# A change to a kernel

A Trainium2 kernel in raw Bass. Each change is traced through the code before it is run; then its result is given, and at the end why.

## The inputs

From the reference program:

~~~python
D_MODEL = 2048
BATCH = 1
SEQ = 512
DEPTH = 1
GRID_W = 64
CTX_LEN = 256
HEAD_DIM = 128
A_Q_HEADS = 6
A_KV_HEADS = 2
B_Q_HEADS = 6
B_KV_HEADS = 2
CONV_CH = D_MODEL - (A_Q_HEADS + B_Q_HEADS) * HEAD_DIM
CONV_WIDTH = 3
WINDOW = 128
Q_BLOCK = 128
ROPE_BASE = 10000.0
ROPE_PAIRS = HEAD_DIM // 4
NORM_EPS = 1e-6
NEG_INF = -1e30
ATTN_SCALE = HEAD_DIM ** -0.5
FFN_HIDDEN = ((8 * D_MODEL + 3 * 256 - 1) // (3 * 256)) * 256
KV_W_A = A_KV_HEADS * HEAD_DIM
KV_W_B = B_KV_HEADS * HEAD_DIM
OFF_AK = 0
OFF_AV = OFF_AK + KV_W_A
OFF_BK = OFF_AV + KV_W_A
OFF_BV = OFF_BK + KV_W_B
KV_COLS = OFF_BV + KV_W_B
OFF_AQ = KV_COLS
OFF_BQ = OFF_AQ + A_Q_HEADS * HEAD_DIM
OFF_CONV = OFF_BQ + B_Q_HEADS * HEAD_DIM
IN_COLS = OFF_CONV + 3 * CONV_CH
N_MOD = 6
kernel_name = "hybrid_parallel_groups_dit_block"
_drawn_inputs = setup_inputs
def setup_inputs(seed: int = 0) -> dict:
    key = jax.random.key(seed)
    ks = jax.random.split(key, 20)
    f32 = jnp.float32
    D, F, L = D_MODEL, FFN_HIDDEN, DEPTH
    def nrm(k, shape, scale):
        return jax.random.normal(k, shape, f32) * scale
    return {
        "x": nrm(ks[0], (BATCH, SEQ, D), 1.0),
        "c": nrm(ks[1], (BATCH, D), 1.0),
        "ctx": nrm(ks[2], (BATCH, CTX_LEN, D), 1.0),
        "c_ctx": nrm(ks[3], (D,), 1.0),
        "w_ada": nrm(ks[4], (L, D, N_MOD * D), D ** -0.5),
        "b_ada": nrm(ks[5], (L, N_MOD * D), 0.01),
        "g_mix_pre": 1.0 + nrm(ks[6], (L, D), 0.02),
        "g_mix_post": 1.0 + nrm(ks[7], (L, D), 0.02),
        "g_ffn_pre": 1.0 + nrm(ks[8], (L, D), 0.02),
        "g_ffn_post": 1.0 + nrm(ks[9], (L, D), 0.02),
        "w_in": nrm(ks[10], (L, D, IN_COLS), D ** -0.5),
        "q_norm": 1.0 + nrm(ks[11], (L, HEAD_DIM), 0.02),
        "k_norm": 1.0 + nrm(ks[12], (L, HEAD_DIM), 0.02),
        "sink": nrm(ks[13], (L, B_Q_HEADS), 1.0),
        "conv_w": nrm(ks[14], (L, CONV_WIDTH, CONV_CH), CONV_WIDTH ** -0.5),
        "w_out": nrm(ks[15], (L, D, D), D ** -0.5),
        "w_gate": nrm(ks[16], (L, D, F), D ** -0.5),
        "w_up": nrm(ks[17], (L, D, F), D ** -0.5),
        "w_down": nrm(ks[18], (L, F, D), F ** -0.5),
    }
def setup_inputs(seed=0):
    import zlib
    import numpy as np
    out = dict(_drawn_inputs(seed))
    spreads = {}
    factors = {'b_ada': 3.278,
     'g_mix_pre': 3.392,
     'g_mix_post': 4.75,
     'g_ffn_pre': 4.723,
     'g_ffn_post': 58.927,
     'q_norm': 35.022,
     'k_norm': 102.883,
     'sink': 8.0}
    for name, (base, spread) in spreads.items():
        noise = np.random.default_rng([zlib.crc32(name.encode()), seed]).standard_normal(out[name].shape)
        drawn = base * np.exp(spread * noise) if base else spread * noise
        out[name] = __import__('jax').numpy.asarray(drawn.astype(out[name].dtype))
    for name, factor in factors.items():
        out[name] = (out[name] * factor).astype(out[name].dtype)
    return out
~~~

## The kernel

This version passes the check below. Parts that the changes do not touch are left out, as marked.

~~~python
from contextlib import ExitStack
import concourse.bass as bass
from concourse import mybir
ALU = mybir.AluOpType
ACT = mybir.ActivationFunctionType
AX = mybir.AxisListType
F32 = mybir.dt.float32
F32R = mybir.dt.float32r
P = 128
D = 2048
KC = D // P
SEQ = 512
CTX = 256
TOK = SEQ + CTX
NQB = SEQ // P
HEADS = 12
# ... lines 17 to 19 left out
EPS = 1e-6
NEG = -1e30
SCALE = float(P) ** -0.5
UCOLS = 256
UCH = 4
# ... lines 25 to 31 stand in the diff
U_IN = ADA0_UNITS
# ... lines 33 to 40 stand in the diff
R_H = BASE
R_C = R_H + 65536
R_QKV = R_C + 32768
R_STAGE = R_QKV + 49152
R_WHI = R_STAGE + 16384
R_WLO = R_WHI + 16384
R_ACC = R_WLO + 16384
R_SMALL = R_ACC + 4096
def slot_in(u):
# ... lines 50 to 59 stand in the diff
def ffn_fills(slot):
    return ADA0_UNITS // 4 + (2 * (IN_JOBS + OUT_JOBS) if slot < 2 else 0)
def key_window(i):
    h, n = divmod(i, NQB)
    if h < A_HEADS:
        return 0, SEQ
    lo, hi = max(n - 1, 0), min(n + 2, NQB)
    return P * lo, P * (hi - lo)
def hybrid_block(nc, a, out):
    ctx = ExitStack()
    def sb(name, shape, at, dt=F32):
        return nc.alloc_sbuf_tensor_at(name, shape, dt, offset=at)
    def sem(name):
        return ctx.enter_context(nc.semaphore(name))
    with ctx:
        PS = ctx.enter_context(nc.psum_tensor("PS", [P, 8, 512], F32))
        psf = PS[:, :, :].rearrange("p b n -> p (b n)")
        xtok = sb("xtok", [P, 6, D], R_H)
        junk = sb("junk", [P, D], R_H + 49152)
        row4 = sb("row4", [4, 1024], R_H + 57344)
        hhi = sb("hhi", [P, KC, SEQ], R_H, F32R)
        hlo = sb("hlo", [P, KC, SEQ], R_H + 32768, F32R)
        tsq = sb("tsq", [P, 2, SEQ], R_H)
        fsum = sb("fsum", [P, SEQ], R_H + 4096)
        otok = sb("otok", [P, NQB, D], R_H + 32768)
        chi = sb("chi", [P, KC, CTX], R_C, F32R)
        clo = sb("clo", [P, KC, CTX], R_C + 16384, F32R)
# ... lines 87 to 95 stand in the diff
        xT = sb("xT", [P, KC, TOK], R_QKV)
        qT = sb("qT", [P, HEADS, SEQ], R_QKV)
        kT = sb("kT", [P, 4, TOK], R_QKV + 24576)
        vv = sb("vv", [P, 6, 512], R_QKV + 36864)
        ktmp = sb("ktmp", [P, 8, TOK], R_QKV)
        xtok2 = sb("xtok2", [P, NQB, D], R_QKV)
        grow = sb("grow", [P, D], R_QKV + 32768)
        h2t = sb("h2t", [P, 3, SEQ], R_QKV + 32768)
        diag = sb("diag", [P, KC, P], R_QKV + 40960)
        facc = sb("facc", [P, KC, SEQ], R_QKV)
        hidhi = sb("hidhi", [P, 4, SEQ], R_QKV + 32768, F32R)
        hidlo = sb("hidlo", [P, 4, SEQ], R_QKV + 40960, F32R)
        stage = sb("stage", [P, RING, UNIT], R_STAGE)
        whi = sb("whi", [P, RING, UNIT], R_WHI, F32R)
        wlo = sb("wlo", [P, RING, UNIT], R_WLO, F32R)
        rows = sb("rows", [P, 2, P], R_ACC)
        acc = sb("acc", [P, 1024], R_ACC)
        sg = sb("sg", [P, 2, SEQ], R_ACC)
        at = [R_SMALL]
        def small(name, shape, dt=F32):
# ... lines 116 to 118 left out
            t = sb(name, shape, at[0], dt)
# ... lines 120 to 122 left out
        ones = small("ones", [P, P])
        prob.append(sb("prob2", [P, TOK], at[0]))
# ... lines 125 to 133 left out
        modc = small("modc", [P, 96])
# ... lines 135 to 156 left out
        v_in = a["w_in"].rearrange("(k p) n -> p k n", p=P)
# ... lines 158 to 167 left out
        stage_in = [sem(f"stage_in{s}") for s in range(RING)]
# ... lines 169 to 175 left out
        lo_ready = sem("lo_ready")
        unit_used = sem("unit_used")
# ... lines 178 to 189 left out
        ada_sum = sem("ada_sum")
        mod_add = sem("mod_add")
        bank_act = sem("bank_act")
# ... lines 193 to 197 left out
        qswap = sem("qswap")
        qsq_made = sem("qsq_made")
        qsum = sem("qsum")
        qdone = sem("qdone")
        zdone = sem("zdone")
        conv_y = sem("conv_y")
# ... lines 204 to 213 left out
        o_hi = sem("o_hi")
        o_lo = sem("o_lo")
# ... lines 216 to 245 left out
        def _(sp):
            def w_load(slot, src):
                sp.dma_start(stage[:, slot, :].rearrange("p (k n) -> p k n", k=UCH), src).then_inc(stage_in[slot], 16)
            for b in range(4):
                for k in range(KC):
                    u = 16 * b + k
                    if u >= RING:
                        sp.wait_ge(lo_ready, u - RING + 1)
                    sp.dma_start(stage[:, u % RING, :], v_ada[:, k, 1024 * b:1024 * b + 1024])\
                        .then_inc(stage_in[u % RING], 16)
            for q in range(2):
                sp.wait_ge(lo_ready, U_IN - 3 + q)
                w_load(q, v_in[:, 4 * q:4 * q + 4, 0:UCOLS])
# ... lines 259 to 268 stand in the diff
                    src = v_out[:, k:k + UCH, bass.ds(j * UCOLS, UCOLS)]
                    sp.wait_ge(lo_ready, U_OUT - 1 + q + 4 * j)
                    w_load(q % 2, src)
            sp.wait_ge(lo_ready, U_FFN)
            sp.wait_ge(ada_used, 128)
            def ffn_loads(g):
                r = 0
                for pair in range(2):
                    for w in (v_gate, v_up):
                        for q in range(4):
                            sp.wait_ge(lo_ready, U_FFN - 3 + r + GROUP_UNITS * g)
                            w_load(r % RING, w[:, 4 * q:4 * q + 4, bass.ds(512 * g + UCOLS * pair, UCOLS)])
                            r += 1
                for d in range(8):
                    sp.wait_ge(lo_ready, U_FFN - 3 + r + GROUP_UNITS * g)
                    w_load(r % RING, v_down[:, bass.ds(4 * g, 4), UCOLS * d:UCOLS * d + UCOLS])
                    r += 1
            with sp.Fori(0, GROUPS) as g:
                ffn_loads(g)
            for t in range(NQB):
                sp.wait_ge(o_made, 2 * t + 2)
                sp.dma_start(o_tok[:, t, :], otok[:, t, :]).then_inc(stored, 16)
            sp.wait_ge(stored, 16 * NQB)
        @block.gpsimd
        def _(pool):
            nc.gpsimd.memset(ones[:], 1.0).then_inc(setup, 1)
            nc.gpsimd.memset(silp[:, :].bitcast(F32), 0.0).then_inc(setup, 1)
            pool.wait_ge(lo_ready, ADA0_UNITS)
            for k in range(KC):
# ... lines 298 to 305 left out
            pool.wait_ge(x1_done, NQB)
            nc.gpsimd.memset(facc[:, :, :].rearrange("p c n -> p (c n)"), 0.0).then_inc(facc_zero, 1)
        @block.scalar
        def _(act):
            def copy_(dst, src):
                return nc.scalar.activation(dst, src, ACT.Copy)
            def split_hi(u, slot, count):
                act.wait_ge(stage_in[slot], 16 * count)
                act.wait_ge(unit_used, u - RING + 1)
                copy_(whi[:, u % RING, :], stage[:, slot, :]).then_inc(hi_ready, 1)
            def sqrt_(use, dst, src):
                act.wait_ge(rms, RSQRT_STEPS * use + 1)
                nc.scalar.activation(dst, src, ACT.Sqrt).then_inc(rms, 1)
            ld = lambda dst, src: act.dma_start(dst, src).then_inc(const_in, 16)
# ... lines 320 to 343 left out
            def keep_row(b):
                act.wait_ge(unit_used, 16 * b + 16)
                if b:
                    act.wait_ge(row_turned, b)
                copy_(row4[:, :], psf[0:4, 1024 * (b % 2):1024 * (b % 2) + 1024]).then_inc(row_kept, 1)
# ... lines 349 to 353 left out
            for u in range(ADA0_UNITS):
                act.wait_ge(stage_in[u % RING], 16 * (u // RING + 1))
                if u >= RING:
                    act.wait_ge(unit_used, u - RING + 1)
                copy_(whi[:, u % RING, :], stage[:, u % RING, :]).then_inc(hi_ready, 1)
# ... lines 359 to 375 left out
            for j in range(KC):
                act.wait_ge(h_t, 2 * j + 1)
                copy_(hhi[:, j, :], xT[:, j, 0:SEQ]).then_inc(h_hi, 1)
                act.wait_ge(h_t, 2 * j + 2)
                copy_(chi[:, j, :], xT[:, j, SEQ:TOK]).then_inc(h_hi, 1)
            def swap(dst, src, done):
                for s in range(4):
                    act.dma_start(dst[32 * (s ^ 1):32 * (s ^ 1) + 32, :], src[32 * s:32 * s + 32, :])\
                        .then_inc(done, 16)
            def k_job(b):
                act.wait_ge(unit_used, U_IN + 8 * b + 4)
                if b:
                    act.wait_ge(kdone, 2)
                else:
                    act.wait_ge(h_lo, 2 * KC)
                copy_(ktmp[:, 0, 0:SEQ], PS[:, 0, :]).then_inc(bank_act, 1)
                copy_(ktmp[:, 0:2, SEQ:TOK], PS[:, 2, :].rearrange("p (s n) -> p s n", s=2)).then_inc(bank_act, 1)
                act.wait_ge(bank_act, 4 * b + 2)
                swap(ktmp[:, 7, 0:SEQ], ktmp[:, 0, 0:SEQ], kswap)
                if b == 0:
                    nc.scalar.activation(ktmp[:, 2, :], ktmp[:, 0, :], ACT.Square).then_inc(ksq, 1)
                    act.wait_ge(bank_dve, 1)
                    nc.scalar.activation(ktmp[:, 3, :], ktmp[:, 1, :], ACT.Square).then_inc(ksq, 1)
            def k_swap_second(b):
                act.wait_ge(bank_dve, 2 * b + 1)
                act.wait_ge(kdone, 2 * b + 1)
                swap(ktmp[:, 7, 0:SEQ], ktmp[:, 1, 0:SEQ], kswap)
            def v_job(b):
                act.wait_ge(unit_used, U_IN + 8 * b + 8)
# ... lines 405 to 431 stand in the diff
                    k_job(0)
                if e == U_IN + 6:
                    sqrt_(1, ktmp[:, 5, :], ktmp[:, 4, :])
                if e == U_IN + 7:
                    k_swap_second(0)
                if e == U_IN + 8:
                    v_job(0)
                    sqrt_(2, ktmp[:, 5, :], ktmp[:, 4, :])
                if e == U_IN + 12:
                    k_job(1)
                if e == U_IN + 14:
# ... lines 443 to 450 stand in the diff
            act.wait_ge(unit_used, U_OUT)
            for c in range(4):
                act.wait_ge(conv_y, c + 1)
                copy_(hhi[:, 12 + c, :], gpre[:, c, :]).then_inc(o_hi, 1)
            def exp_item(i):
                h = i // NQB
# ... lines 457 to 459 left out
                if i == 2:
                    act.wait_ge(qdone, HEADS)
# ... lines 462 to 466 left out
                if h >= A_HEADS:
                    nc.scalar.activation(esink[:, i:i + 1], sinkc[:, h - A_HEADS:h - A_HEADS + 1], ACT.Exp,
                                         bias=nb[:, i:i + 1]).then_inc(es_done, 1)
            def keep_pt(i):
# ... lines 471 to 476 stand in the diff
                      psf[:, 2048 + lo:2048 + lo + w].rearrange("p (k n) -> p k n", n=P)).then_inc(pt_lat, 1)
            def keep_o_hi(h):
                act.wait_ge(o_done, h + 1)
                copy_(hhi[:, h, :], PS[:, 6 + h % 2, :]).then_inc(o_hi, 1)
            for i in range(4 * HEADS + LAG):
                if i < 4 * HEADS:
                    exp_item(i)
                if i >= LAG:
                    keep_pt(i - LAG)
                if i % 4 == 3 and i > 4:
                    keep_o_hi(i // 4 - 1)
            keep_o_hi(HEADS - 1)
            for t in range(NQB):
                act.dma_start(xtok2[:, t, :], a["x"][P * t:P * t + P, :]).then_inc(x2_in, 16)
            def y_squares(j):
                for t in range(NQB):
                    act.wait_ge(bank_dve, 4 + 2 * j + t // 2 + 1)
                    if j or t:
                        act.wait_ge(y_sq, NQB * j + t)
                    nc.scalar.activation(ysq[:], ytok[:, t, UCOLS * j:UCOLS * j + UCOLS], ACT.Square,
                                         accum_out=yss[:, t, j:j + 1]).then_inc(y_sq, 1)
            def keep_gate_row(c):
                act.wait_ge(g_row, c + 1)
                copy_(grow[:, 512 * c:512 * c + 512], PS[:, 6 + c % 2, :]).then_inc(g_kept, 1)
            for u in range(U_OUT + 4, U_FFN + 4):
# ... lines 502 to 504 left out
                else:
                    act.wait_ge(stage_in[u - U_FFN], 16 * (ffn_fills(u - U_FFN) + 1))
                    act.wait_ge(unit_used, e)
                    copy_(whi[:, u % RING, :], stage[:, u - U_FFN, :]).then_inc(hi_ready, 1)
# ... lines 509 to 521 left out
            for j in range(KC):
# ... lines 523 to 528 left out
                copy_(hhi[:, j, :], h2t[:, j % 3, :]).then_inc(h2_hi, 1)
            def squares(d):
                act.wait_ge(unit_used, U_END - 8)
                for j in (2 * d, 2 * d + 1):
# ... lines 533 to 535 left out
                    nc.scalar.activation(tsq[:, j % 2, :], facc[:, j, :], ACT.Square).then_inc(f_sq, 1)
# ... lines 537 to 539 left out
            def keep_f(c):
                act.wait_ge(f_turned, c + 1)
                for t in range(2):
                    copy_(facc_tok[:, c, t, :], PS[:, 4 + t, :]).then_inc(f_kept_act, 1)
            def ffn(g, last):
                for r in range(GROUP_UNITS):
                    def silu(half):
                        act.wait_ge(unit_used, U_FFN + 1 + r + GROUP_UNITS * g)
# ... lines 548 to 550 left out
                    def upper(half):
                        for s in range(2):
                            act.wait_ge(hid_done, 4 * g + 2 * half + s + 1)
                            copy_(hidhi[:, 2 * half + s, :], sg[:, s, :]).then_inc(hid_hi, 1)
# ... lines 555 to 562 left out
                    if not (last and r >= GROUP_UNITS - RING):
                        act.wait_ge(stage_in[r % RING], 16 * (ffn_fills(r % RING) + r // RING + 2) + 96 * g)
                        act.wait_ge(unit_used, U_FFN + 1 + r + GROUP_UNITS * g)
                        copy_(whi[:, r % RING, :], stage[:, r % RING, :]).then_inc(hi_ready, 1)
# ... lines 567 to 571 left out
        def _(dve):
# ... lines 573 to 577 left out
            def split_lo(u, slot):
                dve.wait_ge(hi_ready, u + 1)
                nc.vector.tensor_tensor(wlo[:, u % RING, :], stage[:, slot, :], whi[:, u % RING, :].bitcast(F32),
                                        ALU.subtract).then_inc(lo_ready, 1)
            def rsqrt_head(use, dst, sums, n):
                nc.vector.tensor_scalar(dst, sums, 1.0 / n, EPS, ALU.mult, ALU.add).then_inc(rms, 1)
# ... lines 584 to 625 left out
            nc.vector.tensor_tensor(modc[:, 0:32], msum[:, :, 0], bA[:, 0:32], ALU.add).then_inc(mods, 1)
            nc.vector.tensor_tensor(modx[:, :], msum[:, :, 1], bA[:, 0:32], ALU.add).then_inc(mods, 1)
            dve.wait_ge(mods, 2)
            nc.vector.scalar_tensor_tensor(gain[:, 0, :], modc[:, 16:32], 1.0, g_mix_pre, ALU.add, ALU.mult)\
# ... lines 630 to 634 left out
            def h_full(j):
                nc.vector.tensor_scalar(xT[:, j, 0:SEQ], xT[:, j, 0:SEQ], gain[:, 0, j:j + 1], modc[:, j:j + 1],
# ... lines 637 to 641 left out
            split_lo(U_IN + 2, 0)
            split_lo(U_IN + 3, 1)
            for j in range(KC):
                if j + 2 < KC:
                    h_full(j + 2)
                dve.wait_ge(h_hi, 2 * j + 1)
                nc.vector.tensor_tensor(hlo[:, j, :], xT[:, j, 0:SEQ], hhi[:, j, :].bitcast(F32), ALU.subtract)\
                    .then_inc(h_lo, 1)
                dve.wait_ge(h_hi, 2 * j + 2)
                nc.vector.tensor_tensor(clo[:, j, :], xT[:, j, SEQ:TOK], chi[:, j, :].bitcast(F32), ALU.subtract)\
                    .then_inc(h_lo, 1)
            seen = [0]
            def ada_step():
                n = seen[0]
# ... lines 656 to 662 stand in the diff
                    dve.wait_ge(ada_used, n)
                if k == 0:
                    nc.vector.tensor_scalar(acc[:], w, sil[:, k:k + 1], None, ALU.mult).then_inc(ada_used, 1)
# ... lines 666 to 674 stand in the diff
                nc.vector.tensor_copy(ktmp[:, 1, 0:SEQ], PS[:, 1, :]).then_inc(bank_dve, 1)
            def k_mean(s):
                dve.wait_ge(kstat, s + 1)
                rsqrt_head(1 + s, ktmp[:, 4, :], psf[:, 3072:3072 + TOK], P)
            def k_finish(b, s):
                raw, part, res = ktmp[:, s, :], ktmp[:, 7, 0:SEQ], kT[:, 2 * b + s, :]
                dve.wait_ge(bank_dve, 2 * b + 1)
                dve.wait_ge(bank_act, 4 * b + 2)
# ... lines 683 to 693 left out
                    link(nc.vector.tensor_tensor(part, part, sinT[:], ALU.mult))
                    link(nc.vector.tensor_tensor(res[:, 0:SEQ], raw[:, 0:SEQ], cosT[:], ALU.mult))
                    link(nc.vector.tensor_copy(res[:, SEQ:TOK], raw[:, SEQ:TOK]))
                    nc.vector.tensor_tensor(res[:, 0:SEQ], res[:, 0:SEQ], part, ALU.add).then_inc(kdone, 1)
            def v_job(b):
# ... lines 699 to 708 stand in the diff
                        link(nc.vector.scalar_tensor_tensor(part, part, qgs, sinT[:], ALU.mult, ALU.mult))
                        link(nc.vector.scalar_tensor_tensor(res, raw, qg, cosT[:], ALU.mult, ALU.mult))
                    else:
                        link(nc.vector.tensor_tensor(part, part, sinT[:], ALU.mult))
# ... lines 713 to 727 stand in the diff
                link(nc.vector.tensor_scalar(y, zpad[:, c, 0:SEQ], tap(0, c), None, ALU.mult))
                link(nc.vector.scalar_tensor_tensor(y, zpad[:, c, 1:SEQ + 1], tap(1, c), y, ALU.mult, ALU.add))
                link(nc.vector.scalar_tensor_tensor(y, zpad[:, c, 2:SEQ + 2], tap(2, c), y, ALU.mult, ALU.add))
                nc.vector.tensor_tensor(y, y, gpost[:, c, :], ALU.mult).then_inc(conv_y, 1)
            for u in range(U_IN + 4, U_OUT + 4):
                e = u - 3
                if e == U_IN + 4:
                    k_job(0)
                if e == U_IN + 6:
                    k_mean(0)
                if e == U_IN + 7:
                    k_finish(0, 0)
                    k_mean(1)
                if e == U_IN + 8:
                    v_job(0)
                if e == U_IN + 9:
                    k_finish(0, 1)
                if e == U_IN + 12:
                    k_job(1)
                if e == U_IN + 14:
                    k_finish(1, 0)
                if e == U_IN + 15:
# ... lines 750 to 756 stand in the diff
                    rsqrt_head(3, qss[:, 0, :], PS[:, 7, 0:24], P)
# ... lines 758 to 783 stand in the diff
                s0 = 1024 * (i % 2)
                lo, w = key_window(i)
                dve.wait_ge(s_done, i + 1)
                if h >= A_HEADS:
                    if n > 0:
                        left = psf[:, s0 + 512 - w:s0 + 512 - w + P]
                        link(nc.vector.tensor_tensor(left, left, maskl[:], ALU.add))
                    if n < NQB - 1:
# ... lines 792 to 802 left out
            def normalise(i):
                h = i // NQB
                lo, w = key_window(i)
                dve.wait_ge(p_done, i + 1)
                if h >= A_HEADS:
                    dve.wait_ge(es_done, i - NQB * A_HEADS + 1)
# ... lines 809 to 812 left out
            def keep_pt(i):
                h, n = divmod(i, NQB)
                dve.wait_ge(pt_turned, i + 1)
                if h >= 2:
                    dve.wait_ge(o_done, h - 1)
                nc.vector.tensor_copy(pt[:, h % 2, 4:6, P * n:P * n + P],
                                      PS[:, 5, 0:CTX].rearrange("p (k n) -> p k n", n=P)).then_inc(pt_ctx, 1)
            def keep_o_lo(h):
# ... lines 821 to 833 stand in the diff
            def gate_diag():
                dve.wait_ge(mod_add, 2)
                nc.vector.tensor_tensor(gain[:, 2, :], modc[:, 32:48], g_mix_post, ALU.mult).then_inc(mods, 1)
                dve.wait_ge(mods, 5)
                for k in range(KC):
# ... lines 839 to 841 left out
            def y_job(j):
                dve.wait_ge(unit_used, U_OUT + 4 * j + 4)
                for s in range(2):
                    nc.vector.tensor_copy(ytok[:, 2 * s:2 * s + 2, UCOLS * j:UCOLS * j + UCOLS],
                                          PS[:, 2 * (j % 3) + s, :].rearrange("p (t n) -> p t n", t=2))\
                        .then_inc(bank_dve, 1)
            def y_gate(j):
                dve.wait_ge(y_sq, NQB * j + NQB)
                dve.wait_ge(g_kept, j // 2 + 1)
                y = ytok[:, :, UCOLS * j:UCOLS * j + UCOLS]
                g = grow[:, UCOLS * j:UCOLS * j + UCOLS].unsqueeze(1).broadcast_to([P, NQB, UCOLS])
                nc.vector.tensor_tensor(y, y, g, ALU.mult).then_inc(y_gated, 1)
            gate_diag()
            for u in range(U_OUT + 4, U_FFN + 4):
# ... lines 856 to 860 left out
                for _ in range(ada_steps(u)):
                    ada_step()
# ... lines 863 to 865 left out
            dve.wait_ge(mod_add, 8)
            nc.vector.scalar_tensor_tensor(gain[:, 3, :], modc[:, 64:80], 1.0, g_ffn_pre, ALU.add, ALU.mult)\
                .then_inc(mods, 1)
            nc.vector.tensor_tensor(gain[:, 4, :], modc[:, 80:96], g_ffn_post, ALU.mult).then_inc(mods, 1)
# ... lines 870 to 874 left out
            dve.wait_ge(x2_in, 16 * NQB)
# ... lines 876 to 878 left out
            dve.wait_ge(x1_sq, NQB)
# ... lines 880 to 903 left out
            def ffn(g, last):
                for r in range(GROUP_UNITS):
                    if r in (7, 15):
                        half = r // 8
                        dve.wait_ge(unit_used, U_FFN + 1 + r + GROUP_UNITS * g)
# ... lines 909 to 917 left out
                    if r >= 16:
                        d = r - 16
                        dve.wait_ge(unit_used, U_FFN + 1 + r + GROUP_UNITS * g)
# ... lines 921 to 928 left out
                    if not (last and r >= GROUP_UNITS - RING):
                        dve.wait_ge(hi_ready, U_FFN + RING + 1 + r + GROUP_UNITS * g)
                        nc.vector.tensor_tensor(wlo[:, r % RING, :], stage[:, r % RING, :],
                                                whi[:, r % RING, :].bitcast(F32), ALU.subtract).then_inc(lo_ready, 1)
# ... lines 933 to 952 left out
        def _(pe):
            mm = nc.tensor.matmul
# ... lines 955 to 966 left out
            def turn_rows(b):
                pe.wait_ge(row_kept, b + 1)
                for q in range(8):
                    n = 4 * (8 * b + q)
                    last = nc.tensor.transpose(PS[:, 6, n:n + 4], row4[:, P * q:P * q + P], ident[0:4, 0:4])
                last.then_inc(row_turned, 1)
            pe.wait_ge(silp_ready, 2)
            for u in range(ADA0_UNITS):
                b, k = divmod(u, KC)
                if k == 0 and b >= 2:
                    pe.wait_ge(row_kept, b - 1)
                pe.wait_ge(lo_ready, u + 1)
                c4 = silp[:, 4 * k:4 * k + P]
                for s in range(2):
                    mm(PS[:, 2 * (b % 2) + s, :], c4, whi[:, u % RING, 512 * s:512 * s + 512],
                       start=(k == 0), stop=False)
                    last = mm(PS[:, 2 * (b % 2) + s, :], c4, wlo[:, u % RING, 512 * s:512 * s + 512],
                              start=False, stop=(k == KC - 1))
                last.then_inc(unit_used, 1)
                if 24 <= u < 48:
# ... lines 987 to 991 left out
                    for i in range(4):
                        n = P * (4 * c + i)
                        last = nc.tensor.transpose(PS[:, 4 + g % 2, P * i:P * i + P], xtok[:, t, n:n + P], ident[:])
                    last.then_inc(x_turned, 1)
# ... lines 996 to 1006 stand in the diff
                    u = U_IN + 8 * b + q
                    pe.wait_ge(lo_ready, u + 1)
                    for i in range(UCH):
                        k = UCH * q + i
                        if first:
                            pe.wait_ge(h_lo, 2 * k + 2)
                        for s in range(2):
                            w = wt(u % RING, i, s)
                            three(PS[:, s, :], w, (hhi[:, k, :], hlo[:, k, :]), k == 0, k == KC - 1)
                            last = three(PS[:, 2, CTX * s:CTX * s + CTX], w, (chi[:, k, :], clo[:, k, :]),
                                         (k, s) == (0, 0), (k, s) == (KC - 1, 1))
                    last.then_inc(unit_used, 1)
            def k_sum(s):
# ... lines 1020 to 1022 left out
                mm(PS[:, 6, :], ones[:], ktmp[:, 2 + s, 0:SEQ], start=True, stop=True)
                mm(PS[:, 7, 0:CTX], ones[:], ktmp[:, 2 + s, SEQ:TOK], start=True, stop=True).then_inc(kstat, 1)
            def v_units(b):
                for q in range(4):
                    u = U_IN + 8 * b + 4 + q
                    pe.wait_ge(lo_ready, u + 1)
                    for i in range(UCH):
                        k = UCH * q + i
                        w = (whi[:, u % RING, UCOLS * i:UCOLS * i + UCOLS],
                             wlo[:, u % RING, UCOLS * i:UCOLS * i + UCOLS])
                        for t in range(6):
                            if t < 4:
                                x = (hhi[:, k, P * t:P * t + P], hlo[:, k, P * t:P * t + P])
                            else:
                                x = (chi[:, k, P * (t - 4):P * (t - 3)], clo[:, k, P * (t - 4):P * (t - 3)])
                            last = three(PS[:, 3 + t // 2, UCOLS * (t % 2):UCOLS * (t % 2) + UCOLS], x, w,
                                         k == 0 and t % 2 == 0, k == KC - 1 and t % 2 == 1)
# ... lines 1040 to 1050 stand in the diff
            k_units(0, True)
            v_units(0)
            banks_empty(2, 1)
            k_units(1, False)
            banks_empty(4, 2)
            v_units(1)
            banks_empty(8, 4)
            def product(banks, slot, q, first, last_, x=(hhi, hlo), chunk_ready=None):
                for i in range(UCH):
# ... lines 1060 to 1062 left out
                    for s in range(2):
                        last = three(PS[:, banks + s, :], wt(slot, i, s), (x[0][:, k, :], x[1][:, k, :]),
                                     first and i == 0, last_ and i == UCH - 1)
                return last
            def q_sum(j):
                pe.wait_ge(qsq_made, 2 * j + 2)
                for s in range(2):
                    for n in range(NQB):
                        c = NQB * (2 * j + s) + n
                        last = mm(PS[:, 7, c:c + 1], qsq[:, s, P * n:P * n + P], ones[:, 0:1], start=True, stop=True)
                last.then_inc(qsum, 1)
            def q_units(i3, sums):
                for r in range(3):
# ... lines 1076 to 1093 stand in the diff
                kv = h // GROUP
                lo, w = key_window(i)
                if n == 0:
                    pe.wait_ge(qdone, h + 1)
                if i >= 2:
# ... lines 1099 to 1101 left out
                mm(psf[:, s0 + 512 - w:s0 + 512], qb, kT[:, kv, lo:lo + w], start=True, stop=True)
                mm(psf[:, s0 + 512:s0 + TOK], qb, kT[:, kv, SEQ:TOK], start=True, stop=True).then_inc(s_done, 1)
            def turn(i):
                lo, w = key_window(i)
                pe.wait_ge(pn_done, i + 1)
# ... lines 1107 to 1112 stand in the diff
                for k in range(2):
                    last = nc.tensor.transpose(PS[:, 5, P * k:P * k + P], prob[i % 3][:, 512 + P * k:640 + P * k], ident[:])
                last.then_inc(pt_turned, 1)
            def values(h):
                kv = h // GROUP
# ... lines 1118 to 1124 stand in the diff
                mm(o, vv[:, 4, P * kv:P * kv + P], pt[:, h % 2, 4, :], start=True, stop=False)
                mm(o, vv[:, 5, P * kv:P * kv + P], pt[:, h % 2, 5, :], start=False, stop=False)
                for k in range(4):
                    q0, q1 = (0, SEQ) if h < A_HEADS else (P * max(k - 1, 0), P * min(k + 2, NQB))
                    last = mm(o[:, q0:q1], vv[:, k, P * kv:P * kv + P], pt[:, h % 2, k, q0:q1], start=False,
                              stop=(k == 3))
                last.then_inc(o_done, 1)
            def out_unit(banks, q):
                k0 = UCH * OUT_ORDER[q]
                for i in range(UCH):
                    k = k0 + i
                    w = (whi[:, q, UCOLS * i:UCOLS * i + UCOLS], wlo[:, q, UCOLS * i:UCOLS * i + UCOLS])
                    for t in range(NQB):
                        o = (hhi[:, k, P * t:P * t + P], hlo[:, k, P * t:P * t + P])
                        last = three(PS[:, banks + t // 2, UCOLS * (t % 2):UCOLS * (t % 2) + UCOLS], o, w,
                                     (q, i, t % 2) == (0, 0, 0), (q, i, t % 2) == (3, UCH - 1, 1))
                last.then_inc(unit_used, 1)
            def first_out_unit(q, chunks):
                pe.wait_ge(lo_ready, U_OUT + 1 + q)
                pe.wait_ge(o_lo, chunks)
                out_unit(0, q)
            def gate_row(c):
# ... lines 1147 to 1149 left out
                for i in range(4):
                    last = mm(PS[:, 6 + c % 2, P * i:P * i + P], ones[:], diag[:, 4 * c + i, :], start=True, stop=True)
                last.then_inc(g_row, 1)
            for i in range(4 * HEADS + LAG):
# ... lines 1154 to 1157 left out
                if i == 4 * HEADS + 1:
                    pe.wait_ge(p_done, 4 * HEADS)
# ... lines 1160 to 1171 left out
            pe.wait_ge(pt_lat, 4 * HEADS)
            pe.wait_ge(pt_ctx, 4 * HEADS)
            with pe.Fori(0, 2) as i3:
                for r in range(3):
                    if r == 2:
                        pe.wait_ge(bank_dve, 4 + 2 + 6 * i3)
                    for q in range(4):
                        pe.wait_ge(lo_ready, U_OUT + 5 + 4 * r + q + 12 * i3)
# ... lines 1180 to 1182 left out
            for q in range(4):
                pe.wait_ge(lo_ready, U_FFN - 3 + q)
                out_unit(2, q)
            def turn_x1(j):
                if j >= 2:
                    pe.wait_ge(h2_t, j - 1)
                for t in range(NQB):
                    last = mm(PS[:, 4 + j % 2, P * t:P * t + P], ytok[:, t, P * j:P * j + P], diag[:, t, :],
                              start=True, stop=True)
                last.then_inc(h2_turned, 1)
# ... lines 1193 to 1196 left out
            pe.wait_ge(x1_diag, NQB)
            turn_x1(0)
            turn_x1(1)
            def turn_f(c):
# ... lines 1201 to 1204 left out
                for t in range(NQB):
                    for i in range(4):
                        last = nc.tensor.transpose(PS[:, 4 + t, P * i:P * i + P],
                                                   facc[:, 4 * c + i, P * t:P * t + P], ident[:])
                last.then_inc(f_turned, 1)
            def ffn(g, first=False, last=False):
                r = 0
                for job in range(4):
                    if job < 2:
                        if not first:
                            pe.wait_ge(facc_done, 16 * g - 2 + 2 * job)
# ... lines 1216 to 1219 left out
                    for q in range(4):
                        pe.wait_ge(lo_ready, U_FFN + 1 + r + GROUP_UNITS * g)
                        product(2 * (job % 2), r % RING, q, q == 0, q == 3, (hhi, hlo),
                                h2_chunk if first and job == 0 else None).then_inc(unit_used, 1)
                        r += 1
                for d in range(8):
# ... lines 1226 to 1229 left out
                    pe.wait_ge(lo_ready, U_FFN + 1 + r + GROUP_UNITS * g)
                    product(2 * (d % 2), r % RING, 0, True, True, (hidhi, hidlo),
                            (lambda i: pe.wait_ge(hid_lo, 1 + i + 4 * g)) if d == 0 else None).then_inc(unit_used, 1)
# ... lines 1233 to 1241 left out
            pe.wait_ge(f_sqsum, KC)
            for t in range(NQB):
                last = mm(PS[:, 0, t:t + 1], fsum[:, P * t:P * t + P], ones[:, 0:1], start=True, stop=True)
            last.then_inc(f_stat, 1)
# ... lines 1246 to 1283 left out
~~~

## The check

Each version is built for the chip and then run in the instruction-level simulator with its race detector on. The run must end, and the outputs must be finite and agree with the reference within bounds. A version can fail by a data race, a semaphore race, a deadlock, NaN or inf, wrong values, a read of memory that it has not written, or a refusal by the build. The simulator fills memory that was never written with NaN and refuses most reads of bytes that still belong to an earlier tile.

## Change 1, to the kernel above

~~~diff
--- before.py
+++ after.py
@@ -25,7 +25,10 @@
 UNIT = UCH * UCOLS
 RING = 4
 ADA0_UNITS = 64
-IN_JOBS = 16
+KV_JOBS = 4
+CONV_JOBS = 6
+Q_JOBS = 6
+IN_JOBS = KV_JOBS + CONV_JOBS + Q_JOBS
 OUT_JOBS = 8
 GROUPS = FFN // (4 * P)
 GROUP_UNITS = 24
@@ -33,8 +36,10 @@
 U_OUT = U_IN + 4 * IN_JOBS
 U_FFN = U_OUT + 4 * OUT_JOBS
 U_END = U_FFN + GROUPS * GROUP_UNITS
-U_Q = U_IN + 16
+U_C = U_IN + 4 * KV_JOBS
+U_Q = U_C + 4 * CONV_JOBS
 RSQRT_STEPS = 7
+ADA_ITEM = 4
 LAG = 2
 OUT_ORDER = (0, 3, 1, 2)
 BASE = 16512
@@ -50,10 +55,10 @@
     v = u - U_IN
     return v % 2, ADA0_UNITS // 4 + v // 2 + 1
 def ada_steps(u):
-    if u < U_Q:
-        return (3, 3, 2)[(u - U_IN - RING) % 3]
+    if u < U_C:
+        return (1, 1, 2)[(u - U_IN - RING) % 3]
     if u < U_OUT:
-        return (2, 1, 1, 1, 2, 1, 1, 1, 2, 1, 1, 2)[(u - U_Q) % 12]
+        return (2, 1, 1, 1, 2, 1, 1, 1, 2, 1, 1, 2)[(u - U_C) % 12]
     if U_OUT + 5 <= u < U_OUT + 29:
         return (2, 1, 1)[(u - U_OUT - 5) % 3]
     return 0
@@ -87,9 +92,9 @@
         qraw = sb("qraw", [P, 2, SEQ], R_C)
         qsq = sb("qsq", [P, 2, SEQ], R_C + 4096)
         qsw = sb("qsw", [P, 2, SEQ], R_C + 8192)
-        gpre = sb("gpre", [P, 4, SEQ], R_C)
-        gpost = sb("gpost", [P, 4, SEQ], R_C + 8192)
-        zpad = sb("zpad", [P, 4, SEQ + 2], R_C + 16384)
+        gpre = sb("gpre", [P, 4, SEQ], R_C + 12288)
+        gpost = sb("gpost", [P, 4, SEQ], R_C)
+        zpad = sb("zpad", [P, 4, SEQ + 2], R_C + 20480)
         pt = sb("pt", [P, 2, 6, SEQ], R_C)
         prob = [sb(f"prob{n}", [P, TOK], R_C + 24576 + 3072 * n) for n in range(2)]
         ytok = sb("ytok", [P, NQB, D], R_C)
@@ -259,10 +264,12 @@
             for q in (2, 3):
                 sp.wait_ge(lo_ready, U_IN + q - 1)
                 w_load(q % 2, v_in[:, 4 * q:4 * q + 4, 0:UCOLS])
-            with sp.Fori(1, IN_JOBS) as j:
-                for q in range(4):
-                    sp.wait_ge(lo_ready, U_IN - 1 + q + 4 * j)
-                    w_load(q % 2, v_in[:, 4 * q:4 * q + 4, bass.ds(j * UCOLS, UCOLS)])
+            for start, end, job in ((1, KV_JOBS, 1), (KV_JOBS + Q_JOBS, IN_JOBS, KV_JOBS),
+                                    (KV_JOBS, KV_JOBS + Q_JOBS, KV_JOBS + CONV_JOBS)):
+                with sp.Fori(start, end) as j:
+                    for q in range(4):
+                        sp.wait_ge(lo_ready, U_IN - 1 + q + 4 * (job - start) + 4 * j)
+                        w_load(q % 2, v_in[:, 4 * q:4 * q + 4, bass.ds(j * UCOLS, UCOLS)])
             with sp.Fori(0, OUT_JOBS) as j:
                 for q in range(4):
                     k = UCH * OUT_ORDER[q]
@@ -405,27 +412,31 @@
                 for t in (0, 4):
                     copy_(vv[:, t:t + 2, UCOLS * b:UCOLS * b + UCOLS],
                           PS[:, 3 + t // 2, :].rearrange("p (t n) -> p t n", t=2)).then_inc(bank_act, 1)
+            def conv_job(j):
+                act.wait_ge(unit_used, U_C + 4 * j + 4)
+                if j == 4:
+                    act.wait_ge(zdone, 2)
+                for s in range(2):
+                    c = 2 * (j % 2) + s
+                    dst = (gpre[:, c, :], gpost[:, c, :], zpad[:, c, 1:SEQ + 1])[j // 2]
+                    copy_(dst, PS[:, 2 * (j % 3) + s, :]).then_inc(bank_act, 1)
             def q_job(j):
                 act.wait_ge(unit_used, U_Q + 4 * j + 4)
                 if j == 0:
                     act.wait_ge(kdone, 4)
-                if 0 < j <= 6:
+                    act.wait_ge(conv_y, 4)
+                else:
                     act.wait_ge(qdone, 2 * j)
-                if j <= 5:
+                for s in range(2):
+                    copy_(qraw[:, s, :], PS[:, 2 * (j % 3) + s, :]).then_inc(bank_act, 1)
+                act.wait_ge(bank_act, 20 + 2 * j + 2)
+                for s in range(2):
+                    swap(qsw[:, s, :], qraw[:, s, :], qswap)
+                if j < 3:
+                    if j:
+                        act.wait_ge(qsum, j)
                     for s in range(2):
-                        copy_(qraw[:, s, :], PS[:, 2 * (j % 3) + s, :]).then_inc(bank_act, 1)
-                    act.wait_ge(bank_act, 8 + 2 * j + 2)
-                    for s in range(2):
-                        swap(qsw[:, s, :], qraw[:, s, :], qswap)
-                    if j < 3:
-                        if j:
-                            act.wait_ge(qsum, j)
-                        for s in range(2):
-                            nc.scalar.activation(qsq[:, s, :], qraw[:, s, :], ACT.Square).then_inc(qsq_made, 1)
-                else:
-                    dst = gpre if j < 8 else gpost
-                    for s in range(2):
-                        copy_(dst[:, 2 * (j % 2) + s, :], PS[:, 2 * (j % 3) + s, :]).then_inc(bank_act, 1)
+                        nc.scalar.activation(qsq[:, s, :], qraw[:, s, :], ACT.Square).then_inc(qsq_made, 1)
             for u in range(U_IN + 4, U_OUT + 4):
                 e = u - 3
                 if e == U_IN + 4:
@@ -443,8 +454,12 @@
                     k_swap_second(1)
                 if e == U_IN + 16:
                     v_job(1)
-                if e > U_Q and (e - U_Q) % 4 == 0 and (e - U_Q) // 4 - 1 < 10:
-                    q_job((e - U_Q) // 4 - 1)
+                if e > U_C and (e - U_C) % 4 == 0:
+                    j = (e - U_C) // 4 - 1
+                    if j < CONV_JOBS:
+                        conv_job(j)
+                    else:
+                        q_job(j - CONV_JOBS)
                 if e == U_Q + 16:
                     sqrt_(3, qss[:, 1, :], qss[:, 0, :])
                 split_hi(u, *slot_in(u))
@@ -471,6 +486,8 @@
                 h, n = divmod(i, NQB)
                 lo, w = key_window(i)
                 act.wait_ge(pt_turned, i + 1)
+                if i == NQB:
+                    act.wait_ge(o_lo, 4)
                 if h >= 2:
                     act.wait_ge(o_done, h - 1)
                 copy_(pt[:, h % 2, lo // P:(lo + w) // P, P * n:P * n + P],
@@ -656,7 +673,7 @@
                 b, k = divmod(n, KC)
                 seen[0] += 1
                 w = stage[:, 2 + n % 2, :]
-                if k == 0 and b not in (0, 6):
+                if k == 0 and b not in (0, 5, 6):
                     mod_block(b - 1)
                 dve.wait_ge(ada_in[n % 2], 16 * (n // 2 + 1))
                 if n:
@@ -666,9 +683,9 @@
                 else:
                     nc.vector.scalar_tensor_tensor(acc[:], w, sil[:, k:k + 1], acc[:], ALU.mult, ALU.add)\
                         .then_inc(ada_used, 1)
-            def mod_block(b):
+            def mod_block(b, sums=PS[:, 6, 0:8]):
                 dve.wait_ge(ada_sum, b + 1)
-                nc.vector.tensor_tensor(modc[:, 32 + 8 * b:40 + 8 * b], PS[:, 6, 0:8],
+                nc.vector.tensor_tensor(modc[:, 32 + 8 * b:40 + 8 * b], sums,
                                         bA[:, 32 + 8 * b:40 + 8 * b], ALU.add).then_inc(mod_add, 1)
             def k_job(b):
                 dve.wait_ge(unit_used, U_IN + 8 * b + 4)
@@ -699,10 +716,10 @@
                 dve.wait_ge(unit_used, U_IN + 8 * b + 8)
                 nc.vector.tensor_copy(vv[:, 2:4, UCOLS * b:UCOLS * b + UCOLS],
                                       PS[:, 4, :].rearrange("p (t n) -> p t n", t=2)).then_inc(bank_dve, 1)
-            def q_finish(j):
-                for s in range(2):
+            def q_finish(j, heads=(0, 1)):
+                for s in heads:
                     h = 2 * j + s
-                    dve.wait_ge(bank_act, 8 + 2 * j + 2)
+                    dve.wait_ge(bank_act, 20 + 2 * j + 2)
                     dve.wait_ge(qswap, 128 * j + 128)
                     part, res, raw = qsw[:, s, :], qT[:, h, :], qraw[:, s, :]
                     if h < A_HEADS:
@@ -713,15 +730,11 @@
                         link(nc.vector.tensor_tensor(res, raw, cosT[:], ALU.mult))
                     nc.vector.tensor_tensor(res, res, part, ALU.add).then_inc(qdone, 1)
             def z_job(j):
-                dve.wait_ge(unit_used, U_Q + 4 * j + 4)
-                if j == 10:
-                    dve.wait_ge(bank_act, 8 + 20)
-                    for s in (0, SEQ + 1):
-                        nc.vector.memset(zpad[:, :, s:s + 1], 0.0).then_inc(zdone, 1)
                 for s in range(2):
-                    c = 2 * (j - 10) + s
-                    nc.vector.tensor_tensor(zpad[:, c, 1:SEQ + 1], PS[:, 2 * (j % 3) + s, :], gpre[:, c, :],
-                                            ALU.mult).then_inc(zdone, 1)
+                    c = 2 * (j - 4) + s
+                    dve.wait_ge(bank_act, 8 + 2 * j + s + 1)
+                    z = zpad[:, c, 1:SEQ + 1]
+                    nc.vector.tensor_tensor(z, z, gpre[:, c, :], ALU.mult).then_inc(zdone, 1)
             def conv(c):
                 dve.wait_ge(zdone, 3 + c)
                 y = gpre[:, c, :]
@@ -750,7 +763,11 @@
                     k_finish(1, 1)
                 if e == U_IN + 16:
                     v_job(1)
-                if (e - U_Q) % 4 == 1 and 0 <= (e - U_Q) // 4 - 1 < 6:
+                if e == U_C:
+                    dve.wait_ge(unit_used, U_C)
+                    for s in (0, SEQ + 1):
+                        nc.vector.memset(zpad[:, :, s:s + 1], 0.0).then_inc(zdone, 1)
+                if e > U_Q + 1 and (e - U_Q) % 4 == 1:
                     q_finish((e - U_Q) // 4 - 1)
                 if e == U_Q + 15:
                     dve.wait_ge(qsum, 3)
@@ -758,26 +775,23 @@
                 if e == U_Q + 18:
                     rsqrt_tail(3, qss[:, 0, :], qss[:, 1, :], qss[:, 2, :])
                     link(nc.vector.tensor_scalar(qss[:, 3, :], qss[:, 1, :], SCALE, None, ALU.mult))
-                if e == U_Q + 44:
-                    z_job(10)
-                if e == U_Q + 46:
+                if e == U_C + 20:
+                    z_job(4)
+                if e == U_C + 21:
                     conv(0)
-                if e == U_Q + 47:
+                if e == U_C + 22:
                     conv(1)
-                if e == U_Q + 48:
-                    z_job(11)
+                if e == U_C + 24:
+                    z_job(5)
+                if e == U_C + 25:
+                    conv(2)
+                if e == U_C + 26:
+                    conv(3)
                 for _ in range(ada_steps(u)):
                     ada_step()
                 if u == U_OUT + 2:
-                    mod_block(5)
+                    mod_block(4)
                 split_lo(u, slot_in(u)[0])
-            conv(2)
-            conv(3)
-            for c in range(4):
-                dve.wait_ge(o_hi, c + 1)
-                dve.wait_ge(conv_y, c + 1)
-                nc.vector.tensor_tensor(hlo[:, 12 + c, :], gpre[:, c, :], hhi[:, 12 + c, :].bitcast(F32),
-                                        ALU.subtract).then_inc(o_lo, 1)
             dve.wait_ge(mask_in, 32)
             def row_max(i):
                 h, n = divmod(i, NQB)
@@ -821,13 +835,28 @@
                 dve.wait_ge(o_hi, 4 + h + 1)
                 nc.vector.tensor_tensor(hlo[:, h, :], PS[:, 6 + h % 2, :], hhi[:, h, :].bitcast(F32), ALU.subtract)\
                     .then_inc(o_lo, 1)
+            def keep_conv_lo(c):
+                dve.wait_ge(o_hi, c + 1)
+                dve.wait_ge(conv_y, c + 1)
+                nc.vector.tensor_tensor(hlo[:, 12 + c, :], gpre[:, c, :], hhi[:, 12 + c, :].bitcast(F32),
+                                        ALU.subtract).then_inc(o_lo, 1)
             for i in range(4 * HEADS + LAG):
                 if i < 4 * HEADS:
                     row_max(i)
                 if 1 <= i <= 4 * HEADS:
                     normalise(i - 1)
+                if i < 2:
+                    q_finish(Q_JOBS - 1, (i,))
+                if i == 2:
+                    dve.wait_ge(qdone, HEADS)
                 if i >= LAG:
                     keep_pt(i - LAG)
+                if 2 <= i < 6:
+                    keep_conv_lo(i - 2)
+                if ADA_ITEM <= i < ADA_ITEM + KC:
+                    ada_step()
+                if i == ADA_ITEM + KC:
+                    mod_block(5, PS[:, 5, CTX:CTX + 8])
                 if i % 4 == 0 and i > 4:
                     keep_o_lo(i // 4 - 2)
             keep_o_lo(HEADS - 1)
@@ -996,11 +1025,11 @@
                 if u in (21, 37, 53):
                     turn_rows((u - 21) // 16)
             turn_rows(3)
-            def ada_reduce(b):
+            def ada_reduce(b, bank=6, col=0):
                 pe.wait_ge(ada_used, 16 * b + 16)
                 pe.wait_ge(mod_add, b)
                 for q in range(8):
-                    last = mm(PS[:, 6, q:q + 1], acc[:, P * q:P * q + P], ones[:, 0:1], start=True, stop=True)
+                    last = mm(PS[:, bank, col + q:col + q + 1], acc[:, P * q:P * q + P], ones[:, 0:1], start=True, stop=True)
                 last.then_inc(ada_sum, 1)
             def k_units(b, first):
                 for q in range(4):
@@ -1040,11 +1069,9 @@
                     last.then_inc(unit_used, 1)
                     if b == 0 and q in (1, 2):
                         k_sum(q - 1)
-                    if (b, q) == (0, 3):
+                    if (b, q) == (1, 1):
                         pe.wait_ge(rms, 2 * RSQRT_STEPS + 1)
                         ada_reduce(0)
-                    if (b, q) == (1, 1):
-                        ada_reduce(1)
             def banks_empty(n_act, n_dve):
                 pe.wait_ge(bank_act, n_act)
                 pe.wait_ge(bank_dve, n_dve)
@@ -1076,18 +1103,17 @@
                     pe.wait_ge(bank_act, 4 + 2 * r + 6 * i3)
                     for q in range(4):
                         n = 4 * r + q
-                        pe.wait_ge(lo_ready, U_Q + 1 + n + 12 * i3)
+                        pe.wait_ge(lo_ready, U_C + 1 + n + 12 * i3)
                         product(2 * r, n % RING, q, q == 0, q == 3).then_inc(unit_used, 1)
                         if n == 9:
-                            ada_reduce(2 + i3)
+                            ada_reduce(1 + i3)
                         if n in sums:
                             q_sum(sums[n])
-            q_units(0, {6: 0, 10: 1})
-            q_units(1, {2: 2})
-            with pe.Fori(2, 4) as i3:
+            with pe.Fori(0, 2) as i3:
                 q_units(i3, {})
-            pe.wait_ge(bank_act, 28)
-            pe.wait_ge(zdone, 6)
+            q_units(2, {6: 0, 10: 1})
+            q_units(3, {2: 2})
+            pe.wait_ge(bank_act, 8 + 2 * (CONV_JOBS + Q_JOBS - 1))
             pe.wait_ge(rms, 3 * RSQRT_STEPS + 1)
             def scores(i):
                 h, n = divmod(i, NQB)
@@ -1107,6 +1133,12 @@
                 if i:
                     pe.wait_ge(pt_lat, i)
                     pe.wait_ge(pt_ctx, i)
+                else:
+                    pe.wait_ge(bank_act, 8 + 2 * (CONV_JOBS + Q_JOBS))
+                if i == ADA_ITEM + KC - LAG:
+                    ada_reduce(5, 5, CTX)
+                if i == ADA_ITEM + KC - LAG + 1:
+                    pe.wait_ge(mod_add, 6)
                 for k in range(w // P):
                     s = 512 - w + P * k
                     nc.tensor.transpose(psf[:, 2048 + lo + P * k:2048 + lo + P * k + P], prob[i % 3][:, s:s + P], ident[:])
@@ -1118,7 +1150,7 @@
                 pe.wait_ge(pt_lat, 4 * h + 4)
                 pe.wait_ge(pt_ctx, 4 * h + 4)
                 if h == 0:
-                    pe.wait_ge(mod_add, 6)
+                    pe.wait_ge(mod_add, 5)
                 if h >= 2:
                     pe.wait_ge(o_lo, 4 + h - 1)
                 o = PS[:, 6 + h % 2, :]
~~~

### Trace

1. The hunks in order.
- Constants: `IN_JOBS` stays 16. With `U_IN` = 64: `U_C` = 80, `U_Q` = 104, `U_OUT` = 128, `ADA_ITEM` = 4.
- `ada_steps`: new counts.
- Layout, offsets from `R_C`: `gpre` 12288..20480, `gpost` 0..8192, `zpad` 20480..28704. Unchanged: `qraw` 0..4096, `qsq` 4096..8192, `qsw` 8192..12288, `pt` 0..24576, `prob[0]` 24576..27648, `prob[1]` 27648..30720.
- SP: `w_in` loads ordered kv, conv, q.
- ACT: new `conv_job`, reduced `q_job`, `bank_act` offset 20; `keep_pt(4)` waits `o_lo` ≥ 4.
- DVE: `mod_block` moved; `z_job` in place on `zpad`; memsets at `e == U_C`; last `q_finish`, `keep_conv_lo`, 16 `ada_step`s and `mod_block(5)` enter the attention loop.
- PE: `ada_reduce` gains bank and column; block 5 goes to `PS[:, 5, 256:264]`; the `zdone` ≥ 6 wait goes.

2. SP loads. The threshold is `U_IN - 1 + q + 4*(job - start + j)`. The second loop, j = 10..15, gives positions 4..9; the third, j = 4..9, positions 10..15. Position p, quarter q is unit 64+4p+q and waits `lo_ready` ≥ 63+4p+q, the split two units back on the same slot. Columns: j = 10 starts at 2560 = `OFF_CONV`; j = 4 starts at 1024 = `OFF_AQ`. Order and columns agree.

3. Ada counts. u = 68..79: four times (1,1,2) = 16. u = 80..127: the pattern sums to 16, four times, 64; total 80. `mod_block(b-1)` runs for b = 1..4 at n = 16, 32, 48, 64, and `mod_block(4)` at u = 130. Attention adds n = 80..95; the out phase 32 more. Does `ada_reduce(0)` deadlock? It follows unit 77 and needs `ada_used` ≥ 16, reached in iteration u = 79 (e = 76), whose waits need only `unit_used` ≥ 76. `ada_reduce(1)` follows unit 89 and needs 32, reached at u = 91 (e = 88). The later blocks repeat at a stride of 12. No cycle arises.

4. `bank_act` counts. After kv: 8. Conv job j ends at 8+2j+2, so 20 after six. Q job j ends at 22+2j, the last at 32. `z_job` waits 8+2j+s+1, the exact copy. PE waits `4 + 2r + 6*i3` before job 3·i3+r; job 3 waits 10, the end of job 0 on banks 0-1. All evacuation is now ACT's, so this one wait frees the banks. The final wait is 30: job 10 on banks 2-3 is out, banks 0-1 earlier. Job 11 uses banks 4-5, and `turn(0)` waits 32 before writing there.

5. `zdone` counts. Memsets give 2; `z_job(4)` gives 3, 4; `z_job(5)` gives 5, 6. `conv(c)` waits 3+c. `conv_job(4)` waits 2. These match. The memsets overwrite `clo` bytes (16384..32768) only after `unit_used` ≥ 80, the last `v_units` read. `conv_job(0)` waits 84, so `gpre` and `gpost` are also clear of `chi`/`clo`.

6. `gpost` under `qraw`/`qsq`. `q_job(0)` waits `conv_y` ≥ 4 before writing. `conv(3)` sits at e = 106 (u = 109); ACT waits at e = 108, having issued `split_hi` through 110. DVE is not blocked by that wait. `conv(3)` waited `zdone` ≥ 6, so the removed PE wait is implied through `conv_y` and `bank_act`.

7. `pt` against `gpre`. `pt[:, 1]` spans 12288..24576, over `gpre`. ACT's `keep_pt(4)` waits `o_lo` ≥ 4. The fourth `keep_conv_lo` is at DVE i = 5; `row_max(5)` needs `scores(5)`, which depends on items before ACT's i = 6. DVE's `keep_pt(4)` writes chunks 4:6 of half 1, bytes 20480..24576: dead `zpad`, not `gpre`. Closed by `o_lo`.

8. `pt[:, 0]` against `q_finish(5)`. `pt[:, 0]` covers `qraw` and `qsw`. DVE waits `qdone` ≥ 12 at i = 2 before `keep_pt(0)`; ACT waits the same in `exp_item(2)`, ahead of its `keep_pt(0)`. Is `qdone` = 12 reachable? `q_finish(0..4)` run at e = 109..125; e = 129 exceeds the last e, 128. Heads 10 and 11 run at i = 0 and 1, needing `bank_act` ≥ 32 and `qswap` ≥ 768, both issued by `q_job(5)` at e = 128. `q_job(5)` waits `qdone` ≥ 10. `scores` for heads 10, 11 come much later. Reachable.

9. `prob[0]`, `prob[1]` over the tail of `zpad`. `exp_item(0)` follows `q_job(0)` on ACT, which waited `conv_y` ≥ 4. Ordered.

10. Bank 5 at the new reduce. `turn(18)` waits `pt_lat`, `pt_ctx` ≥ 18, then `ada_used` ≥ 96 and `mod_add` ≥ 5. DVE's last attention `ada_step` is at i = 19, after `keep_pt(17)`; it needs `scores(19)`, which with `LAG` = 2 precedes `turn(18)` in PE's loop (order lines left out). PE then writes columns 256..264 and increments `ada_sum` to 6. After that it issues the transposes of `turn(18)`: bank 4 and `PS[:, 5, 0:256]`, then `pt_turned` = 19.

11. Can DVE read bank 5 while those transposes write it? `mod_block(5)` waits only `ada_sum` ≥ 6, which fires before the transposes. The Trainium skill, "PSUM — Partial Sum Buffer", states that two engines on one bank and quadrant collide even at disjoint columns, so this needs an order. In DVE iteration i = 20, `keep_pt(18)` comes first and waits `pt_turned` ≥ 19, the completion of the last transpose. `mod_block(5)` follows in the same iteration, since 20 = `ADA_ITEM + KC`. The next writer, `turn(19)`, waits `mod_add` ≥ 6. Both sides are closed.

12. Do the transposes spoil the sums? The same page says such a write clears the bank's written-bits, not its data. Columns 256..264 are untouched, and each single matmul carries `start=True`. ACT's `keep_pt` reads `psf` 2048+lo..2048+lo+w ≤ 2560, bank 4 only.

13. `acc` reuse. n = 80 (i = 4) overwrites `acc` without a `mod_block`; `mod_block(4)` at u = 130 waited `ada_sum` ≥ 5, so the matmuls reading `acc` were complete. n = 96 follows `mod_block(5)`. `values(0)` writes bank 6 after `mod_add` ≥ 5, the last read of the sums there. `gate_diag` needs only 2.

14. The ada loads. `ada_step` waits `ada_in` and reads `stage[:, 2 + n % 2]`; the Pool loader's waits are in lines left out. The slots stay free until SP's `ada_used` ≥ 128 wait. DVE's step count is still 128.

15. `o_lo` ordering. `keep_conv_lo(0..3)` at i = 2..5 precede `keep_o_lo(0)` at i = 8, so `keep_o_lo(h)` brings `o_lo` to 4+h+1. `hlo[:, 12+c]` is written after `o_hi`, which follows `unit_used` ≥ 128. `z_job(5)` reads `gpre[:, 2:4]`, copied at `bank_act` 11-12, below its wait of 19. `conv(c)` overwrites `gpre[c]` only after the `zdone` of its reader. The tuple in `conv_job` indexes c ≤ 3, within every shape. All new operands are SBUF, or PSUM on DVE/ACT/PE.

16. Weighing. No count disagrees and no wait cycle was found in the printed lines. The riskiest new access is DVE's read of `PS[:, 5, CTX:CTX + 8]` beside the transposes; `keep_pt(18)`'s `pt_turned` wait before it and `pe.wait_ge(mod_add, 6)` after it close it. The version is expected to pass.

Verdict before the run: it passes the check (chance of passing: 72 in 100).

### Result

The version passed the check.

## Why change 1 passed

A near version failed with a data race:

~~~text
PsumBankConflict: PSUM bank conflict (core 0): PE WRITE(PS) and the earlier DVE READ(PS) both use PSUM bank 5, partitions 0-31, and nothing orders them: the earlier instruction is DVE instruction #538 and engine PE is only synchronized with DVE instructions through #537.
Prior Instruction I-3646 : DVE TensorTensor wait:S[ada_sum]>=6 out=[dt.float32@modc_99_set+72:[[96, 128], [1, 8]]] in=[dt.float32@PS_set+2816:[[4096, 128], [1, 8]], dt.float32@colA_94_set+72:[[128, 128], [1, 8]]] op=AluOpType.add  update:S[mod_add]++1
[cut]
~~~

From that version to this one:

~~~diff
--- before.py
+++ after.py
@@ -856,5 +856,5 @@
                 if ADA_ITEM <= i < ADA_ITEM + KC:
                     ada_step()
-                if i == ADA_ITEM + KC + 2:
+                if i == ADA_ITEM + KC:
                     mod_block(5, PS[:, 5, CTX:CTX + 8])
                 if i % 4 == 0 and i > 4:
@@ -1136,6 +1136,8 @@
                 else:
                     pe.wait_ge(bank_act, 8 + 2 * (CONV_JOBS + Q_JOBS))
-                if i == ADA_ITEM + KC:
+                if i == ADA_ITEM + KC - LAG:
                     ada_reduce(5, 5, CTX)
+                if i == ADA_ITEM + KC - LAG + 1:
+                    pe.wait_ge(mod_add, 6)
                 for k in range(w // P):
                     s = 512 - w + P * k
~~~

The easiest place to break is PSUM bank 5. The change puts the block-5 sums at `PS[:, 5, CTX:CTX + 8]`, in the bank that every `turn(i)` writes at columns 0..255. The rule comes from the Trainium skill, "PSUM — Partial Sum Buffer": two engines on one bank and quadrant collide even at disjoint columns, so both sides of DVE's read need an order.

Before the read: `mod_block(5, ...)` runs at DVE i = 20, after `keep_pt(18)` has waited `pt_turned` ≥ 19, the end of `turn(18)`'s transposes. After the read: `turn(19)` waits `pt_ctx` ≥ 19, which covers DVE only through `keep_pt(18)`; `pe.wait_ge(mod_add, 6)` covers the read itself.

The near version lacked that wait. It reduced in `turn(20)` and read at i = 22, after `keep_pt(20)`. The message names this read: `wait:S[ada_sum]>=6`, `PS_set+2816` (5·512 + 256), `modc` at +72 (32 + 8·5). PE is synchronized through #537 and the read is #538, which fits `keep_pt(20)` directly before it. The PE write is not named; it is likely the first bank-5 transpose of `turn(21)`. The older `keep_pt` reads of bank 5 were always covered by `pt_ctx`. A chip run: not run.

The trace in hindsight. Step 11 decided it: it named the bank-5 read and both orders, `pt_turned` ≥ 19 and `pe.wait_ge(mod_add, 6)`, whose absence failed the near version.



Steps 7, 10 and 14 rested on left-out lines (the `scores` waits, PE's loop order, the Pool loader); the simulator pass settles them as free of deadlock and race.

To carry over. When a change parks a small result in spare columns of a PSUM bank that a loop keeps writing, check that the new reader waits for the previous write to that bank, and that the waits before the next write cover the new reader itself, not only the instruction before it.
